# A change to a kernel

A Trainium2 kernel in raw Bass. Each change is traced through the code before it is run; then its result is given, and at the end why.

## The inputs

From the reference program:

~~~python
D_MODEL = 1024
BATCH = 1
SEQ = 512
DEPTH = 2
CTX_LEN = 256
GRID_W = 64
MIX_WIDTH = D_MODEL
GLA_HEADS = 4
GLA_DV = MIX_WIDTH // 2 // GLA_HEADS
GLA_DK = GLA_DV // 2
GLA_RANK = 16
GLA_TAU = 16.0
GLA_CHUNK = 64
GLA_K_W = GLA_HEADS * GLA_DK
GLA_V_W = GLA_HEADS * GLA_DV
FOURIER_GROUPS = 4
FOURIER_WIDTH = MIX_WIDTH // 4
CONV_GROUPS = 4
CONV_WIDTH = MIX_WIDTH - GLA_V_W - FOURIER_WIDTH
CONV_K = 3
FFN_HIDDEN = -(-8 * D_MODEL // (3 * 256)) * 256
RMS_EPS = 1e-6
N_MOD = 6
STATE_COLS = GLA_K_W + GLA_V_W + 2 * GLA_RANK
IN_COLS = STATE_COLS + GLA_K_W + GLA_V_W + FOURIER_WIDTH + 3 * CONV_WIDTH
STATE_SPLITS = [GLA_K_W, GLA_K_W + GLA_V_W, GLA_K_W + GLA_V_W + GLA_RANK]
kernel_name = "hybrid_gla_fourier_conv_dit_block"
_drawn_inputs = setup_inputs
def setup_inputs(seed: int = 0) -> dict:
    key = jax.random.key(seed)
    ks = jax.random.split(key, 24)
    f32 = jnp.float32
    D = D_MODEL
    def nrm(k, shape, scale):
        return jax.random.normal(k, shape, f32) * scale
    def gain(k, shape):
        return 1.0 + 0.05 * jax.random.normal(k, shape, f32)
    return {
        "x": nrm(ks[0], (BATCH, SEQ, D), 1.0),
        "c": nrm(ks[1], (BATCH, D), 1.0),
        "ctx": nrm(ks[2], (BATCH, CTX_LEN, D), 1.0),
        "c_ctx": nrm(ks[3], (D,), 1.0),
        "w_mod": nrm(ks[4], (DEPTH, D, N_MOD * D), 0.5 * D ** -0.5),
        "b_mod": nrm(ks[5], (DEPTH, N_MOD * D), 0.02),
        "g_mix_pre": gain(ks[6], (DEPTH, D)),
        "g_mix_post": gain(ks[7], (DEPTH, D)),
        "g_ffn_pre": gain(ks[8], (DEPTH, D)),
        "g_ffn_post": gain(ks[9], (DEPTH, D)),
        "w_in": nrm(ks[10], (DEPTH, D, IN_COLS), D ** -0.5),
        "w_dec_f": nrm(ks[11], (DEPTH, GLA_RANK, GLA_K_W), GLA_RANK ** -0.5),
        "b_dec_f": nrm(ks[12], (DEPTH, GLA_K_W), 0.1),
        "w_dec_b": nrm(ks[13], (DEPTH, GLA_RANK, GLA_K_W), GLA_RANK ** -0.5),
        "b_dec_b": nrm(ks[14], (DEPTH, GLA_K_W), 0.1),
        "gla_norm_w": gain(ks[15], (DEPTH, GLA_V_W)),
        "conv_w": nrm(ks[16], (DEPTH, CONV_K, CONV_WIDTH), CONV_K ** -0.5),
        "conv_b": nrm(ks[17], (DEPTH, CONV_WIDTH), 0.02),
        "w_out": nrm(ks[18], (DEPTH, MIX_WIDTH, D), MIX_WIDTH ** -0.5),
        "w_ffn_in": nrm(ks[19], (DEPTH, D, 2 * FFN_HIDDEN), D ** -0.5),
        "w_ffn_out": nrm(ks[20], (DEPTH, FFN_HIDDEN, D), FFN_HIDDEN ** -0.5),
    }
def setup_inputs(seed=0):
    import zlib
    import numpy as np
    out = dict(_drawn_inputs(seed))
    spreads = {}
    factors = {'ctx': 2.79,
     'c_ctx': 4.06,
     'g_mix_post': 3.214,
     'g_ffn_post': 3.18,
     'b_dec_f': 4.914,
     'b_dec_b': 4.862,
     'gla_norm_w': 5.357,
     'conv_b': 8.0}
    for name, (base, spread) in spreads.items():
        noise = np.random.default_rng([zlib.crc32(name.encode()), seed]).standard_normal(out[name].shape)
        drawn = base * np.exp(spread * noise) if base else spread * noise
        out[name] = __import__('jax').numpy.asarray(drawn.astype(out[name].dtype))
    for name, factor in factors.items():
        out[name] = (out[name] * factor).astype(out[name].dtype)
    return out
~~~

## The kernel

This version passes the check below. Parts that the changes do not touch are left out, as marked.

~~~python
import itertools
from contextlib import ExitStack
import numpy as np
import concourse.bass as bass
from concourse import mybir
from concourse.alu_op_type import AluOpType as ALU
F32 = mybir.dt.float32
F32R = mybir.dt.float32r
I32 = mybir.dt.int32
ACT = mybir.ActivationFunctionType
P = 128
DEPTH, D, SEQ, CTX = 2, 1024, 512, 256
TOK = SEQ + CTX
KT = D // P
# ... lines 15 to 17 left out
BLOCKS = (8, 8, 6)
# ... lines 19 to 31 left out
RAW, RING = 2, 4
# ... lines 33 to 45 left out
def fast_pairs(b):
    first = sum(BLOCKS[:b])
    return range(max(first, FAST), first + BLOCKS[b])
def normal_pairs(L, b):
    first = sum(BLOCKS[:b])
    return range(first, min(first + BLOCKS[b], FAST) if L == 0 else first + BLOCKS[b])
def tiles_of(L):
    return (4, 5, 0, 1, 2, 3) if L == 0 else (0, 1, 2, 3)
def build_order():
    modk = lambda L, g, ks: order.extend(("modk", L, g, k) for k in ks)
    order = [("pos", 0)]
    order += [("sq", 0, 0, 0, k) for k in range(KT)] + [("rstd", 0, 0, 0)]
    modk(0, 0, range(KT // 2))
    order += [("sq", 0, 0, 1, k) for k in range(KT)] + [("rstd", 0, 0, 1)]
    modk(0, 0, range(KT // 2, KT))
    order += [("mturn", 0, 0)]
    order += [("nrm", 0, 0, s, k) for s in range(2) for k in range(KT)]
    order += [("head", -1, 1, j, s) for s in range(2) for j in range(2)]
    def tail(L, w):
        nxt = (L, 1) if w == 0 else (L + 1, 0)
        more = nxt[0] < DEPTH
        late = lambda m: order.append(("late", L, w, m))
        piece = lambda *ks: modk(1, w, () if w else ks)
        def steps(kind, s, ks):
            if kind == "res":
# ... lines 71 to 76 stand in the diff
            if (L, w) == (0, 0) or m < RING:
                order.append(("ahead", L, w, m))
        if L == 0:
            late(0)
            order.append(("mean", L, w, 0))
            late(1)
            ahead(0)
            take(0)
            steps("res", 0, (0, 1))
            take(1)
            for i in range(3):
                late(2 + i)
                if not w or i == 0:
                    ahead(1 + i)
                steps("sq", 0, ((0,), (1, 2), (3, 4))[i])
                piece(2 + i)
# ... lines 93 to 129 stand in the diff
            steps("nrm", 1, range(KT))
            piece(7)
            order.append(("head", L, w, 0, 1))
            if not w:
                order.append(("mturn", 1, w))
            order.append(("head", L, w, 1, 1))
        else:
            late(0)
            order.append(("mean", L, w, 0))
            late(1)
            take(0)
            steps("res", 0, (0, 1))
            take(1)
            if more:
                ahead(0)
            for i in range(4):
                if more and i == 3:
                    steps("sq", 0, (5, 6, 7))
                late(2 + i)
                if i < 3:
                    steps("sq", 0, ((0,), (1, 2), (3, 4))[i])
# ... lines 151 to 172 stand in the diff
                order.extend(("head", L, w, j, 1) for j in range(4))
            else:
                late(6)
                take(6)
                order.append(("send", 0))
                late(7)
                take(7)
                order.append(("mean", L, w, 1))
                steps("res", 1, (0, 2, 4, 6, 1, 3, 5, 7))
                order.append(("send", 1))
    for L in range(DEPTH):
        z, t, s, d = list(range(TT_ALL)), list(range(6)), list(range(12)), list(range(12))
        m = list(range(2 * KT, 6 * KT))
        for x, (name, j, _) in enumerate(W_IN):
            order.append(("proj", L, x))
            if 1 <= x <= 3:
                order.append(("z", L, z.pop(0)))
                order.append(("z", L, z.pop(0)))
# ... lines 191 to 199 left out
            if x == max(DOTS[L]):
                order.extend(("mcoef", L, i) for i in range(2, 5 if L else 6))
# ... lines 202 to 229 left out
        first = 0
# ... lines 231 to 235 left out
        for b, nb in enumerate(BLOCKS):
            if normal_pairs(L, b):
                order.append(("ffn_in", L, b, first))
# ... lines 239 to 245 left out
            first += nb
# ... lines 247 to 249 left out
def chunks_of(e):
    kind, L = e[0], e[1]
# ... lines 252 to 264 left out
    if kind == "ffn_out":
        first = sum(BLOCKS[:e[2]])
        return [("fout", L, m, first, BLOCKS[e[2]]) for m in range(KT)]
    return []
def tokens(L, name=None):
# ... lines 270 to 274 left out
def parts(e):
    both = e[1] == 0 or (e[0] in ("sq", "rstd", "nrm") and e[2] == 0)
    return [(0, SEQ, 0), (SEQ, TOK, 1)] if both else [(0, SEQ // 2, 0), (SEQ // 2, SEQ, 0)]
def sums_before(L, w):
    return KT * (4 * L + 2 * w)
def span(e):
    return parts(e)[e[3]]
FOUR_UNITS = ("N1", "N0", "G0", "G1")
FULL = ("z", "turn", "suffix", "dstate", "four", "gate", "score", "o", "msq", "mean")
class Plan:
    def __init__(self):
        self.n0, self.full, self.before, self.acc = {}, {}, {}, {}
        n, used, kinds, copies, acc = 0, dict.fromkeys(("A0", "A1", "N0", "N1", "G0", "G1"), 0), {}, {}, 0
        g = 0
        for e in ORDER:
# ... lines 290 to 301 left out
            elif kind in ("z", "turn", "four"):
                if kind == "turn":
                    units = ["G0", "G1"]
                elif kind == "four":
                    units = [FOUR_UNITS[tiles_of(L).index(e[2]) % 4]]
# ... lines 307 to 338 left out
            elif kind == "mean" or kind == "sq" and e[4] == 0:
                units = ["G0" if kind == "sq" and e[1:4] == (1, 1, 1) else "G1" if kind == "sq" and e[3] == 0 else f"N{e[3]}"]
# ... lines 341 to 351 left out
    def tile_turn(L, tt):
        return tiles_of(L).index(tt) % 2
PLAN = Plan()
PIECES = [e for e in ORDER if e[0] == "modk"]
PIECE = {e: i for i, e in enumerate(PIECES)}
# ... lines 357 to 361 left out
LOW_V = (0, 3, 5, 7)
SQ, NRM, RES = ({e: i + 1 for i, e in enumerate(x for x in ORDER if x[0] == kind)} for kind in ("sq", "nrm", "res"))
# ... lines 364 to 367 left out
LOWS = {e: i + 1 for own in (True, False)
        for i, e in enumerate(x for x in ORDER if x[0] == "nrm" and (x[4] in LOW_V) == own)}
# ... lines 370 to 382 left out
KEPT = {n + RING + j: (L, j) for (L, _), n in TWICE.items() for j in range(4)}
# ... lines 384 to 386 left out
def piece_before(p):
    if PIECES[p][1:3] == (1, 0) and PIECES[p][3] < 2:
        return PLAN.n0[("proj", 0, 19)] + RAW + RING - 1
    if PIECES[p][1:] == (1, 0, 7):
        return PLAN.n0[("late", 0, 0, 0)] + 11
    return PLAN.n0[PIECES[p - 2]] + RAW + RING - 1
def tile_before(t):
    L = TILES[t][1]
    if t - (L0_TILES if L else 0) < SLOTS:
        return PLAN.n0[("proj", 1, 0)] + RING if L else PLAN.n0[("proj", 0, 1)] + RAW + RING - 1
    return PLAN.n0[TILES[t - SLOTS]] + RAW + RING
def bass_hybrid_block(nc: bass.Bass, stream, pairs, modw, modv, vecs, xT, pos_row, pos_col, cols, wdec, masks, mats, wide, x_keep, out):
    with ExitStack() as ctx:
# ... lines 400 to 403 left out
        first = ExitStack()
        with first:
            raw0 = sb("raw0", [P, KT - 2, MW], stack=first)
        h_hi = sb("h_hi", [P, KT, TOK], F32R)
        h_lo = sb("h_lo", [P, KT, TOK], F32R)
        raw = sb("raw", [P, RAW, 1024])
# ... lines 410 to 479 left out
            S = sb("S", [P, 2, 12, 2, DV], stack=mix)
# ... lines 481 to 499 left out
        A = [ps("A0", 1024), ps("A1", 1024)]
        N = ps("N", 1024)
        G = [ps("G0", 512), ps("G1", 512)]
# ... lines 503 to 506 left out
        raw_in = [sem(f"raw_in{j}") for j in range(RAW)]
# ... lines 508 to 525 left out
        haff_ready, hhi_ready = sem("haff_ready"), sem("hhi_ready")
        yn_ready, rstd_copied, half_done = sem("yn_ready"), sem("rstd_copied"), sem("half_done")
        hlo_ready_p, hlo_ready_v = sem("hlo_ready_p"), sem("hlo_ready_v")
# ... lines 529 to 532 left out
        t_sum, t_hi, t_lo, t1_moved, h_whole = sem("t_sum"), sem("t_hi"), sem("t_lo"), sem("t1_moved"), sem("h_whole")
# ... lines 534 to 536 left out
        def col(L, at, n=1):
            return par[:, L * PCOLS + at:L * PCOLS + at + n]
        def turn(L, tt):
            return tiles_of(L).index(tt) % 2
        def nth(L, tt):
            return 6 * L + tiles_of(L).index(tt)
        def chunk_at(n):
            if n in KEPT:
                own, j = KEPT[n]
                if own == 0 and j >= 2:
# ... lines 547 to 565 left out
        def proj(L, name, j):
            return ("proj", L, [w[:2] for w in W_IN].index((name, j)))
        def h_wait(eng, L, w, s, k):
            e = ("nrm", L, w, s, k)
            eng.wait_ge(hlo_ready_v if k in LOW_V else hlo_ready_p, LOWS[e])
# ... lines 571 to 573 left out
        def sum_bank(e):
            at = PLAN.before[e if e[0] == "mean" else ("sq",) + e[1:4] + (0,)][0][0]
# ... lines 576 to 588 left out
        affine = {k: (N[:, 0:SEQ], A[1][:, 0:SEQ])[i % 2] for i, k in enumerate(LOW_V)}
        def affine_at(e):
            t0, t1, _ = span(e)
            return affine[e[4]][:, 0:t1 - t0] if ("rstd",) + e[1:4] in IN_PSUM and e[4] in LOW_V else y[:, e[4], t0:t1]
# ... lines 593 to 661 left out
        def got(q, pos):
            return 2 * q + READ_ACT.index(pos) + 1
        def summed(q, pos):
            return 5 * q + READ_DVE.index(pos) + 1
# ... lines 666 to 669 left out
        def _(sp):
# ... lines 671 to 711 left out
            for n in range(N_CHUNKS):
# ... lines 713 to 730 left out
                if n == RAW:
# ... lines 732 to 735 left out
                if n >= RAW:
                    sp.wait_ge(lo_done, n - RAW + 1)
                sp.dma_start(raw[:, n % RAW, 0:WIDTH[n]], stream[n, :, 0:WIDTH[n]]).then_inc(raw_in[n % RAW], 16)
                if n == RING - 1:
                    sp.dma_start(wd[:, :], wdec[:, 0, :]).then_inc(wd_in, 16)
                    for dst, src in ((mask, masks), (mat, mats), (chan, wide[:, 0:256]), (one_v, wide[:, 384:512])):
                        sp.dma_start(dst[:], src).then_inc(consts_in, 16)
        @block.gpsimd
        def _(pool):
            done = [0]
            pool.wait_ge(coef_step, 1)
            def low(n, i=None):
# ... lines 748 to 750 left out
                pool.tensor_tensor(lo, like_chunk(n, raw[:, n % RAW, 0:WIDTH[n]]), hi.bitcast(F32),
                                   ALU.subtract).then_inc(lo_done, 1)
            def low_until(end):
                while done[0] < end:
                    n = done[0]
                    same = next((m for m in range(n, end) if WIDTH[m] != WIDTH[n] or (m in KEPT) != (n in KEPT)), end)
                    rounds = (same - n) // 4
                    if rounds > 1:
                        with pool.Fori(0, rounds, 1) as i:
                            for j in range(4):
                                low(n + j, i)
                        n += 4 * rounds
                    for m in range(n, same):
                        low(m)
                    done[0] = same
            for e in ORDER:
                if e[0] == "res" and e in YN:
                    low_until(N_CHUNKS)
                    k, (t0, t1, _) = e[4], span(e)
                    pool.wait_ge(rstd_copied, 1)
                    pool.tensor_tensor(y[:, k, t0:t1], y[:, k, t0:t1], rstd[:, t0:t1], ALU.mult).then_inc(yn_ready, 1)
                if e[0] == "fold":
                    low_until(PLAN.n0[("wout", e[1])])
                    T = tokens(e[1])
                    for ch in range(2):
                        pool.wait_ge(four_hi, 2 * e[1] + ch + 1)
                        pool.tensor_tensor(h_lo[:, 4 + ch, 0:T], fy[:, ch, 0:T], h_hi[:, 4 + ch, 0:T].bitcast(F32),
                                           ALU.subtract).then_inc(four_lo, 1)
                if e[0] == "fast":
                    low_until(n_out(e[2]))
                    for pair in fast_pairs(e[2]):
                        q = pair - FAST
                        for pos in LOW_P:
                            lo = f_weight(w_lo, q, pos)
                            src = A_raw(q, *WHOLE[pos]) if pos in WHOLE else ring_f(q, pos)
                            pool.wait_ge(f_hi, 7 * q + pos + 1)
                            if pos == 2:
# ... lines 788 to 794 stand in the diff
                                       ALU.subtract).then_inc(hlo_ready_p, 1)
            low_until(N_CHUNKS)
        @block.tensor
        def _(pe):
            def unit_free(e):
                for u, before in PLAN.before[e]:
                    if before:
                        pe.wait_ge(free[u], before)
            def split_matmul(dst, n, ranges, k, src, first, last):
                (wh, wl), (hi, lo) = k_tile(n, k), src
                for a, b, p in ((wh, hi, 0), (wh, lo, 1), (wl, hi, 2)):
                    for t0, t1, at in ranges:
# ... lines 807 to 814 stand in the diff
                    m = split_matmul(dst, n, ranges, k, src, i == 0, i == K - 1)
                return m
            def modulate(e):
                _, L, g, k = e
                p, dst = PIECE[e], G[0]
                unit_free(e)
                if p == 0:
                    pe.wait_ge(csil_ready, 1)
                pe.wait_ge(*piece_in(p))
                for j in range(4):
                    mm = pe.matmul(dst[32 * j:32 * j + 32, 0:512], csil[:, k, :], piece_at(p)[:, 512 * j:512 * j + 512],
                                   start=(k == 0), stop=(k == KT - 1))
                mm.then_inc(mod_used, 1)
            def own_part(e, s):
                t0, t1, _ = parts(e)[s]
                return [(t0, t1, t0)]
            H = (h_hi, h_lo)
            for e in ORDER:
                kind, L = e[0], e[1]
                n0 = PLAN.n0[e]
                if kind == "modk":
                    modulate(e)
                elif kind == "mturn":
                    if MTURN[e] == 1:
                        pe.wait_ge(ident_in, 16)
                    pe.wait_ge(mrow_ready, MTURN[e])
                    for b in range(4):
                        mm = pe.transpose(G[0][:, b * P:(b + 1) * P], mrow[:, b * P:(b + 1) * P], ident[:, :])
                    mm.then_inc(mod_turned, 1)
                elif kind == "proj":
                    name, j, _ = W_IN[e[2]]
                    if e[2] < 2:
                        continue
                    unit_free(e)
# ... lines 849 to 870 stand in the diff
                    n = TWICE[e[1:3]] + e[3] if e[1:3] in TWICE else n0
                    lo_wait(pe, n)
                    src, K = (H, KT) if e[2] == 0 else ((g_hi, g_lo), BLOCKS[2])
                    dst = A[e[3] % 2][:, SEQ // 2:] if L else A[e[3] % 2]
                    if e == ("late", 1, 0, 0):
                        pe.wait_ge(ylo_ready, 6 + len(tiles_of(1)))
                    project(dst, n, own_part(e, 1), src, K=K).then_inc(chunk_used, 1)
                elif kind == "z":
                    tt = e[2]
                    unit_free(e)
                    read_out(pe, proj(L, "lr", 0))
                    pe.wait_ge(lr_ones, L + 1)
                    pe.wait_ge(wd_in, 16 * (L + 1))
                    rows = slice(64 * (tt % 2), 64 * (tt % 2) + 33)
                    pe.matmul(unit_of(e), lrT[rows, tt * P:(tt + 1) * P], wd[rows, :],
                              start=True, stop=True).then_inc(full["z"], 1)
                elif kind == "turn":
                    unit_free(e)
# ... lines 889 to 929 left out
                elif kind == "dft":
# ... lines 931 to 936 left out
                    ab = [t[:, 0:4, :].rearrange("p a b -> p (a b)") for t in H]
# ... lines 938 to 940 left out
                    for ch in range(2):
                        for a, tt in enumerate(tts):
                            for part in range(2):
                                at = 512 * part + (HALF_SEQ if ctx_part else 0)
                                dst = A[ch][:, at:at + w]
                                lhs = [t[:, tt * 512 + ch * 256 + part * P:tt * 512 + ch * 256 + (part + 1) * P] for t in ab]
                                o = (2 * a + part) * w
                                first = a == 0 if ctx_part else e[2] == 0
                                last = a == 1 if ctx_part else e[2] == 3
                                for p, (l, r) in enumerate(((lhs[0], w_hi), (lhs[0], w_lo), (lhs[1], w_hi))):
                                    m = pe.matmul(dst, l, r[:, s, o:o + w], start=(first and p == 0), stop=(last and p == 2))
# ... lines 952 to 999 left out
                elif kind == "wout":
                    pe.wait_ge(four_lo, 2 * (L + 1))
                    pe.wait_ge(conv_ready, 2 * (L + 1))
                    def ready(k):
                        if k == 0:
                            pe.wait_ge(ylo_ready, 6 * L + (2 if L else 6))
                    if L:
                        for j in range(KT):
                            lo_wait(pe, n0 + j)
                            pe.wait_ge(free[f"A{j % 2}"], PLAN.acc[e][j % 2] + j // 2)
                            project(A[j % 2], n0 + j, own_part(e, 0), H, ready=ready, first=4).then_inc(half_done, 1)
                        continue
                    with pe.Fori(0, KT // 4, 1) as i:
                        for j in range(4):
                            pe.wait_ge(lo_done, 4 * i + (n0 + j + 1))
                            pe.wait_ge(free[f"A{j % 2}"], 2 * i + (PLAN.acc[e][j % 2] + j // 2))
                            project(A[j % 2], n0 + j, own_part(e, 0), H, ready=ready, first=4).then_inc(chunk_used, 1)
                elif kind == "ffn_in":
                    first = 4 if e[2] == 0 else 0
                    def ffn_chunk(j, i=None):
                        pe.wait_ge(lo_done, (0 if i is None else 4 * i) + (n0 + j + 1))
                        pe.wait_ge(free[f"A{j % 2}"], (0 if i is None else 2 * i) + (PLAN.acc[e][j % 2] + j // 2))
                        project(A[j % 2], n0 + j, in_banks(tokens(L)), H).then_inc(chunk_used, 1)
                    for j in range(4 if L else 2, first):
                        ffn_chunk(j)
                    with pe.Fori(0, (2 * len(normal_pairs(L, e[2])) - first) // 4, 1) as i:
                        for j in range(first, first + 4):
                            ffn_chunk(j, i)
                elif kind == "fast":
                    moving = [h_block(0, 0), h_block(1, 0), t_block(2), h_block(0, 1), t_block(3), h_block(1, 1), t_block(4)]
                    def product(q, pos):
# ... lines 1031 to 1039 left out
                        dst = bank(q, pos)
                        if pos in LOW_S:
                            pe.wait_ge(f_lo_v, 2 * q + LOW_S.index(pos) + 1)
                        else:
                            pe.wait_ge(f_lo, 5 * q + LOW_P.index(pos) + 1)
                        wh, wl, (hi, lo) = f_weight(w_hi, q, pos), f_weight(w_lo, q, pos), moving[pos]
                        for k in range(4):
                            cols = slice(k * P, (k + 1) * P)
                            for a, b, p in ((wh, hi, 0), (wh, lo, 1), (wl, hi, 2)):
                                m = pe.matmul(dst, a[:, cols], b[:, k, :], start=(k == 0 and p == 0),
# ... lines 1050 to 1059 left out
                elif kind == "ffn_out":
                    last = 1 + HID * L + sum(BLOCKS[:e[2] + 1])
                    pe.wait_ge(g_ready, last - 1)
                    ranges = in_banks(tokens(L)) if e[2] < 2 else own_part(e, 0)
                    def ready(k):
                        if k == BLOCKS[e[2]] - 1:
                            pe.wait_ge(g_ready, last)
                    def out_chunk(j, i=None):
# ... lines 1068 to 1073 left out
                        project(A[j % 2], n0 + j, ranges, (g_hi, g_lo), K=BLOCKS[e[2]],
                                ready=ready).then_inc(half_done if e[2] == 2 else chunk_used, 1)
# ... lines 1076 to 1092 left out
                elif kind == "sq":
# ... lines 1094 to 1101 left out
        def _(act):
            steps = [0]
            def link(ins):
                steps[0] += 1
                ins.then_inc(act_step, 1)
                act.wait_ge(act_step, steps[0])
            def high(n, i=None, per=4, width=None):
                if n >= N_CHUNKS:
                    return
                r = 16 * (n // RAW + 1)
                act.wait_ge(raw_in[n % RAW], r if i is None else (16 * per // RAW) * i + r)
                width = width or (WIDTH[n] if i is None else 1024)
                src = raw[:, n % RAW, 0:width]
                if n in KEPT:
                    act.activation(chunk_at(n)[0], like_chunk(n, src), ACT.Copy).then_inc(hi_done, 1)
                    return
                if n >= RING:
                    before = replaced(n) + 1
                    act.wait_ge(chunk_used, before if i is None else per * i + before)
                act.activation(w_hi[:, n % RING, 0:width], src, ACT.Copy).then_inc(hi_done, 1)
# ... lines 1122 to 1153 left out
            def fast_pair(b, q, last):
# ... lines 1155 to 1168 left out
                if last:
                    high(n_out(b))
# ... lines 1171 to 1178 left out
                if last:
                    high(n_out(b) + 1)
# ... lines 1181 to 1187 left out
                if last:
                    high(n_out(b) + 2)
# ... lines 1190 to 1192 left out
                if last:
                    act.wait_ge(f_lo, 5 * (q + 1))
                    act.wait_ge(sums_ready, 4 * (q + 1))
                    high(n_out(b) + 3)
# ... lines 1197 to 1200 left out
            for e in ORDER:
# ... lines 1202 to 1210 left out
                elif e == ("mturn", 0, 0):
                    for j in range(RAW):
                        high(j)
                elif kind == "proj":
                    name, j, _ = W_IN[e[2]]
                    T = tokens(L, name)
# ... lines 1217 to 1224 left out
                    if name == "u":
                        high(n0 + RING)
# ... lines 1227 to 1229 left out
                    if name == "lr":
# ... lines 1231 to 1233 left out
                        high(n0 + RING)
                        act.preload_act_table_set(LN_SET)
                        continue
                    dst = {"k": kT[:, j % 2, 0:T], "v": (vst if j < 2 else cgz)[:, j % 2, 0:T], "q": qT[:, j % 2, 0:T],
                           "f": uF[:, j % 2, 0:T], "c": cgz[:, j % 2, 0:T], "b": bg[:, j % 2, 0:T], "r": r_s[:, j, 0:T]}[name]
                    src = src[:, 0:T]
                    if e[2] > 1:
                        dst, src = by_bank(dst, T), out_banks(PLAN.acc[e], T)
                    if name == "r":
                        m = act.activation(dst, src, ACT.Silu)
                    else:
                        m = act.activation(dst, src, ACT.Copy, scale=DK ** -0.5 if name == "q" else 1.0)
                    m.then_inc(free[f"A{PLAN.acc[e]}"], 1)
                    if not (L == 0 and 1 <= e[2] <= 3):
                        high(n0 + RING)
                    if (name, j) == ("r", 3):
                        act.preload_act_table_set(LN_SET)
                elif kind == "z":
# ... lines 1252 to 1256 left out
                    if L == 0 and e[2] % 2:
                        high(n0 - 1 + RING)
                elif kind == "turn":
                    j = e[2]
                    act.wait_ge(full["turn"], PLAN.full[e])
                    dst = ktok[:, :, j * P:(j + 1) * P] if j < 2 else vtok[:, :, (j - 2) * P:(j - 1) * P]
                    for half, (a, b) in enumerate(((0, 4), (4, 6))):
                        m = act.activation(dst[:, a:b, :], G[half][:, 0:(b - a) * P].rearrange("p (a b) -> p a b", b=P), ACT.Copy)
                        m.then_inc(free[f"G{half}"], 1)
                elif kind == "suffix":
                    g, tt = STEPS[e[2]]
                    act.wait_ge(full["suffix"], PLAN.full[e])
                    act.activation(eu[:, g, :], N[:, 512:512 + KW], ACT.Exp)
                    m = act.activation(dec[:, e[2], :], N[:, 768:772], ACT.Exp)
                    m.then_inc(free["N1"], 1)
                elif kind == "four":
                    tt = e[2]
                    act.wait_ge(full["four"], PLAN.full[e])
                    ab = h_hi[:, 0:4, :].rearrange("p a b -> p (a b)")
                    act.activation(ab[:, tt * 512:(tt + 1) * 512], unit_of(e), ACT.Copy).then_inc(ab_hi, 1)
                elif kind == "dft":
                    if chunk_kind(n0 + RING) == "dft":
                        high(n0 + RING)
                    if e[2] == 0:
                        for j in range(2):
# ... lines 1282 to 1289 stand in the diff
                        m.then_inc(free["A0"], 1)
                elif kind == "fold":
                    for ch in range(2):
                        act.wait_ge(four_f, 2 * L + ch + 1)
                        act.activation(h_hi[:, 4 + ch, 0:tokens(L)], fy[:, ch, 0:tokens(L)], ACT.Copy).then_inc(four_hi, 1)
                elif kind == "gate":
                    tt, g = e[2], e[3]
                    b = turn(L, tt)
                    act.wait_ge(full["gate"], PLAN.full[e])
                    src = G[g][:, :].rearrange("p (r w t) -> p r w t", r=2, w=2)
                    if nth(L, tt) - 6 * L >= 2:
                        act.wait_ge(full["o"], 6 * L + tiles_of(L).index(tt) - 1)
                    elif tiles_of(L).index(tt) == 0:
                        read_out(act, ("dstate", L, 11))
                        act.wait_ge(conv_f, 2 * (L + 1))
                    act.activation(E[:, b, 0, g, :, :], src[:, :, 1, :], ACT.Exp)
                    act.activation(E[:, b, 2, g, :, :], src[:, :, 1, :], ACT.Exp, scale=-1.0)
                    m = act.activation(E[:, b, 1, g, :, :], src[:, :, 0, :], ACT.Exp)
                    m.then_inc(free[f"G{g}"], 1)
                elif kind == "o":
                    b = turn(L, e[2])
                    act.wait_ge(full["o"], PLAN.full[e])
                    if tiles_of(L).index(e[2]) >= 1:
# ... lines 1313 to 1319 stand in the diff
                    q = nth(L, e[2])
                    act.wait_ge(full["msq"], PLAN.full[e])
                    if tiles_of(L).index(e[2]) >= 2:
                        act.wait_ge(ylo_ready, q - 1)
                    flat = rb[:, b, :, :].rearrange("p (q r) t -> p q (r t)", q=2)
                    link(act.activation(flat, o_all(b, 1), ACT.Ln, bias=eps[:, 0:1]))
                    act.activation(flat, flat, ACT.Exp, scale=-0.5).then_inc(orstd_ready, 1)
                    act.wait_ge(yg_ready, q + 1)
                    act.activation(y_all(h_hi, e[2]), rb[:, b, :, :].rearrange("p (q r) t -> p q r t", q=2), ACT.Copy).then_inc(yhi_ready, 1)
                elif kind == "wout":
# ... lines 1330 to 1343 stand in the diff
                            high(n0 + j + RING, i)
                elif kind == "ffn_in" and L == 0:
                    act.preload_act_table_set("silu_and_others")
                    for q in range(FAST):
                        c = n0 + 2 * q
                        if q < 2:
                            high(c + RING)
                        elif q == 2:
                            first_hi(0, 0)
                        act.wait_ge(chunk_used, c + 1)
                        act.wait_ge(g_ready, q + 1)
                        gate, a_out = (by_bank(sil[:, 0:TOK], TOK), out_banks(0, TOK)) if q else (sil[:, 0:TOK], A[0][:, 0:TOK])
                        act.activation(gate, a_out, ACT.Silu).then_inc(free["A0"], 1)
                        if q == 0:
                            act.wait_ge(hlo_ready_v, LOWS[("nrm", 0, 1, 1, LOW_V[-1])])
                            for k in LOW_V:
                                for t0, t1, v in segments(TOK)[1:]:
                                    act.activation(y[:, k, t0:t1], y[:, k, t0:t1], ACT.Identity,
                                                   bias=coef[:, 0, 3, k, v:v + 1]).then_inc(h_whole, 1)
                        if q < 2:
                            high(c + 1 + RING)
# ... lines 1365 to 1376 left out
                elif kind == "ffn_in":
# ... lines 1378 to 1381 left out
                    def gate_pair(q, i=None):
                        c, at = n0 + 2 * q, 0 if i is None else i
                        high(c + RING, i)
                        act.wait_ge(chunk_used, 4 * at + (c + 1))
                        act.wait_ge(g_ready, 2 * at + (p0 + q + 1))
                        own = 512 * q if i is None else 0
                        act.activation(sil[:, 0:T], A[0][:, own:own + T], ACT.Silu).then_inc(free["A0"], 1)
                        high(c + 1 + RING, i)
# ... lines 1390 to 1392 left out
                    first = 2 if e[2] == 0 else 0
                    for q in range(first):
                        gate_pair(q)
                    with act.Fori(0, (nb - first) // 2, 1) as i:
                        for q in range(first, first + 2):
                            gate_pair(q, i)
                elif kind == "ffn_out" and n0 + KT + RING > N_CHUNKS:
                    for j in range(RING):
                        high(n0 + j + RING)
                elif kind == "ffn_out" and L == 0 and e[2] < 2:
                    for j in range(4):
                        high(n0 + j + RING)
                    for j in range(4):
                        first_hi(e[2] + 1, j)
                elif kind == "ffn_out" and L == 0:
                    act.wait_ge(f_used, 7 * (HID - FAST))
                    for j in range(RING):
# ... lines 1410 to 1413 left out
                        high(n0 + j + RING)
                elif kind == "ffn_out":
                    with act.Fori(0, KT // 4, 1) as i:
                        for j in range(4):
                            high(n0 + j + RING, i, width=WIDTH[n0] if e[2] == 2 else None)
                elif kind == "ahead":
                    high(TWICE[e[1:3]] + KT + e[3] if e[1:3] in TWICE else PLAN.n0[("late",) + e[1:]] + RING)
# ... lines 1421 to 1425 left out
                elif kind == "sq":
                    s, k = e[3:]
                    t0, t1, _ = span(e)
                    first = e[1] == 0 and e[2] == 0
                    if first and s:
                        act.wait_ge(ctx_in, 16)
                    act.wait_ge(xnew_ready, k + 1 if first else KT + RES[before_pre(e)])
# ... lines 1433 to 1437 left out
                elif kind == "rstd":
                    act.wait_ge(sq_used, SQ[("sq",) + e[1:] + (KT - 1,)])
                    normalise(e, ("sq",) + e[1:] + (0,))
                elif kind == "nrm":
                    k, (t0, t1, v) = e[4], span(e)
                    act.wait_ge(haff_ready, NRM[e])
                    dst = h_hi if k in LOW_V else y
                    m = act.activation(dst[:, k, t0:t1], affine_at(e), ACT.Identity, bias=coef[:, L, 3 * e[2], k, v:v + 1])
                    if k not in LOW_V:
# ... lines 1447 to 1449 left out
                    if e[1:4] == (0, 1, 0) and k in LOW_V:
                        act.activation(y[:, k, t0:t1], affine_at(e), ACT.Identity,
                                       bias=coef[:, L, 3, k, v:v + 1]).then_inc(h_whole, 1)
                elif e == ("head", -1, 1, 0, 0):
                    for j in range(RAW, RING):
                        high(j)
                elif kind == "keep":
                    s = e[2]
                    t0, t1, _ = parts(("nrm", L, 0))[s]
# ... lines 1459 to 1461 left out
                elif kind == "send":
                    s = e[1]
                    t0, t1, _ = parts(("res", 1, 1))[s]
# ... lines 1465 to 1470 left out
        def _(dve):
            steps = [0]
            def link(ins):
                steps[0] += 1
                ins.then_inc(dve_step, 1)
                dve.wait_ge(dve_step, steps[0])
# ... lines 1477 to 1578 left out
            for e in ORDER:
# ... lines 1580 to 1618 left out
                elif kind == "proj":
                    name, j, _ = W_IN[e[2]]
                    T = tokens(L, name)
# ... lines 1622 to 1681 left out
                elif kind == "four":
                    tt = e[2]
                    q = 6 * L + tiles_of(L).index(tt)
# ... lines 1685 to 1688 left out
                elif kind == "dft":
                    T = tokens(L)
# ... lines 1691 to 1695 left out
                elif kind == "halves":
                    dve.wait_ge(chunk_used, PLAN.n0[("dft", L, 3 if L else 4)] + 1)
                    for dst, src in halves_of(L, 1):
                        m = dve.tensor_copy(dst, src)
# ... lines 1700 to 1713 left out
                elif kind == "gate":
                    tt, g = e[2], e[3]
                    b = turn(L, tt)
                    if tiles_of(L).index(tt) == 0 and g == 0:
# ... lines 1718 to 1726 left out
                elif kind == "score":
                    b = turn(L, e[2])
                    dve.wait_ge(full["score"], PLAN.full[e])
                    if tiles_of(L).index(e[2]) >= 2:
                        dve.wait_ge(full["o"], nth(L, e[2]) - 1)
                    own = mask[:, :, :].rearrange("p g (o t) -> p g o t", o=1).to_broadcast([P, 2, 2, P])
                    for hp in range(2):
                        scores = N[:, hp * 512:hp * 512 + 512].rearrange("p (g r t) -> p g r t", g=2, r=2)
                        dve.copy_predicated(Pm[:, b, hp, :, :, :], own, scores).then_inc(free[f"N{hp}"], 1)
# ... lines 1736 to 1758 left out
                elif kind in ("wout", "ffn_out"):
                    last = kind == "wout" or e[2] == 2
                    add = kind == "ffn_out" and e[2] > 0
                    t0, t1, _ = parts(e)[0] if last else (0, tokens(L), 0)
# ... lines 1763 to 1767 left out
                    def evict(j, i=None):
                        ym = y[:, j:j + 1, t0:t1] if i is None else y[:, bass.ds(4 * i + j, 1), t0:t1]
                        src = A[j % 2][:, t0:t1].rearrange("p (a t) -> p a t", a=1)
                        if last and (L or kind == "ffn_out"):
                            dve.wait_ge(half_done, KT * list(TWICE).index((L, int(kind == "ffn_out"))) + j + 1)
# ... lines 1773 to 1794 left out
                elif kind == "take":
                    w, m = e[2:]
                    t0, t1, _ = parts(e)[1]
# ... lines 1798 to 1818 left out
                elif kind == "ffn_in" and L == 0:
                    for q in range(FAST):
# ... lines 1821 to 1831 left out
                        if q == 0:
                            dve.wait_ge(hhi_ready, NRM[("nrm", 0, 1, 1, KT - 1)])
                            dve.wait_ge(h_whole, 2 * len(LOW_V))
# ... lines 1835 to 1850 left out
                elif kind == "ffn_in":
                    T, nb = tokens(L), BLOCKS[e[2]]
                    p0 = HID * L + e[3]
                    def gate_pair(q, i=None):
# ... lines 1855 to 1857 left out
                        own = 512 * q if i is None else 0
                        dve.tensor_tensor(sil[:, 0:T], sil[:, 0:T], A[1][:, own:own + T], ALU.mult).then_inc(free["A1"], 1)
# ... lines 1860 to 1863 left out
                    first = 2 if e[2] == 0 else 0
                    for q in range(first):
                        gate_pair(q)
                    with dve.Fori(0, (nb - first) // 2, 1) as i:
                        for q in range(first, first + 2):
# ... lines 1869 to 1883 left out
                            marked(free["N1"])
                    else:
                        if e in YN:
                            dve.wait_ge(yn_ready, YN[e])
                        else:
                            link(dve.tensor_tensor(y[:, k, t0:t1], y[:, k, t0:t1], rstd[:, t0:t1], ALU.mult))
                        dve.scalar_tensor_tensor(x[:, k, t0:t1], y[:, k, t0:t1], gate, x[:, k, t0:t1], ALU.mult,
                                                 ALU.add).then_inc(xnew_ready, 1)
                elif kind == "nrm":
                    w, s, k = e[2:]
                    t0, t1, v = span(e)
                    if k == 0:
                        dve.wait_ge(rstd_ready, RSTD[("rstd", L, w, s)])
                    at = ("rstd", L, w, s)
                    if e[1:4] == (0, 1, 0) and k in LOW_V[2:]:
                        dve.wait_ge(h_whole, LOW_V.index(k) - 1)
                    dve.scalar_tensor_tensor(affine_at(e), x[:, k, t0:t1], coef[:, L, 3 * w + 1, k, v:v + 1],
                                             rstd_at(at), ALU.mult, ALU.mult).then_inc(haff_ready, 1)
# ... lines 1902 to 1909 stand in the diff
                    if k == KT - 1 and at in IN_PSUM:
                        if e[1:4] == (0, 1, 0):
                            dve.wait_ge(h_whole, 3)
                        marked(free["G1"])
                        before = ("mean", L, w - 1, 0) if w else ("mean", L - 1, 1, 0)
                        if before in IN_PSUM:
                            marked(free["N0"])
def stream_layout(a):
    out = np.zeros((N_CHUNKS, P, 1024), np.float32)
    ang = lambda n: 2 * np.pi * (np.outer(np.arange(n), np.arange(n)) % n) / n
    dft = {}
    for n in (SEQ, CTX):
        s = 1.0 / np.sqrt(n * 64.0)
        dft[n] = (np.cos(ang(n)) * s, -np.sin(ang(n)) * s)
    def tile(w, k0, K, m):
        return w[k0 * P:(k0 + K) * P, m:m + P].reshape(K, P, -1).transpose(1, 0, 2)
    for e in ORDER:
        for i, c in enumerate(chunks_of(e)):
            dst = out[PLAN.n0[e] + i]
            if c[0] == "dft":
                n, tts, h = (SEQ, (c[1],), HALF_SEQ) if c[1] < 4 else (CTX, (0, 1), HALF_CTX)
                for i, (s, q) in enumerate(itertools.product(tts, range(2))):
                    dst[:, i * h:(i + 1) * h] = dft[n][q][s * P:(s + 1) * P, 0:h]
# ... lines 1933 to 1935 left out
            k0, K = (c[3], c[4]) if c[0] == "fout" else (0, KT)
            m = c[2] if c[0] == "in" else c[2] * P
            dst[:, 0:K * P] = tile(w, k0, K, m).reshape(P, K * P)
            if c[0] == "in" and c[2] == C_LR:
                both = dst.reshape(P, KT, P)
# ... lines 1941 to 1949 left out
def mod_layout(a):
    out = np.zeros((len(PIECES), P, 4, 4, P), np.float32)
    for (_, L, g, k), dst in zip(PIECES, out):
        w = a["w_mod"][L][k * P:(k + 1) * P, MW * g:MW * (g + 1)].reshape(P, 4, 4, P)
        dst[...] = w.transpose(0, 2, 1, 3)
# ... lines 1955 to 1962 left out
    before, after = same & (s_ <= t_), same & (s_ >= t_)
# ... lines 1964 to 1992 left out
    for L in range(DEPTH):
# ... lines 1994 to 1997 left out
    for L in range(DEPTH):
# ... lines 1999 to 2025 left out
~~~

## The check

Each version is built for the chip and then run in the instruction-level simulator with its race detector on. The run must end, and the outputs must be finite and agree with the reference within bounds. A version can fail by a data race, a semaphore race, a deadlock, NaN or inf, wrong values, a read of memory that it has not written, or a refusal by the build. The simulator fills memory that was never written with NaN and refuses most reads of bytes that still belong to an earlier tile.

## Change 1, to the kernel above

~~~diff
--- before.py
+++ after.py
@@ -71,6 +71,8 @@
                 order.extend(("res", L, w, s, k) for k in ks)
             elif more:
                 order.extend((kind,) + nxt + (s, k) for k in ks)
+        def head(j, s, a, b):
+            order.append(("head", L, w, j, s, a, b))
         def take(m):
             order.append(("take", L, w, m))
         def ahead(m):
@@ -93,37 +95,42 @@
                 steps("res", 0, (2 * i + 2, 2 * i + 3))
                 take(2 + i)
             if w:
-                ahead(2)
-                ahead(3)
                 steps("sq", 0, (5,))
                 late(5)
                 steps("sq", 0, (6, 7))
+                ahead(2)
+                take(5)
             else:
+                ahead(4)
                 steps("sq", 0, (5, 6, 7))
                 late(5)
-            take(5)
             order.append(("rstd",) + nxt + (0,))
             if w:
                 order.append(("keep", 1, 0))
-            ahead(4)
             late(6)
-            ahead(5)
-            steps("nrm", 0, range(3))
+            steps("nrm", 0, range(2))
+            if not w:
+                take(5)
+            steps("nrm", 0, (2,))
             late(7)
-            ahead(6)
+            ahead(3 if w else 5)
             take(6)
             piece(5)
             steps("nrm", 0, (3, 4))
             take(7)
+            ahead(6)
+            head(0, 0, 0, 5)
             steps("nrm", 0, (5, 6))
             order.append(("mean", L, w, 1))
             steps("nrm", 0, (7,))
             ahead(7)
-            order.append(("head", L, w, 0, 0))
+            head(0, 0, 5, KT)
             piece(6)
             steps("res", 1, range(KT))
-            order.append(("head", L, w, 1, 0))
-            steps("sq", 1, range(KT))
+            head(1, 0, 0, 5)
+            steps("sq", 1, range(4))
+            head(1, 0, 5, KT)
+            steps("sq", 1, range(4, KT))
             if w:
                 order.append(("keep", 1, 1))
             order.append(("rstd",) + nxt + (1,))
@@ -151,22 +158,29 @@
                     if more:
                         ahead(1 + i)
                     steps("res", 0, (2 * i + 2, 2 * i + 3))
-                take(2 + i)
+                if i < 3 or not more:
+                    take(2 + i)
             if more:
                 order.append(("rstd",) + nxt + (0,))
                 late(6)
-                steps("nrm", 0, range(3))
+                steps("nrm", 0, range(2))
+                take(5)
+                steps("nrm", 0, (2,))
                 late(7)
                 take(6)
                 steps("nrm", 0, (3, 4))
                 take(7)
+                head(0, 0, 0, 5)
                 steps("nrm", 0, (5, 6))
                 order.append(("mean", L, w, 1))
                 steps("nrm", 0, (7,))
-                order.extend((("head", L, w, 0, 0), ("head", L, w, 1, 0)))
+                head(0, 0, 5, KT)
+                order.append(("head", L, w, 1, 0))
                 steps("res", 1, range(KT))
-                order.append(("head", L, w, 2, 0))
-                steps("sq", 1, range(KT))
+                head(2, 0, 0, 5)
+                steps("sq", 1, range(4))
+                head(2, 0, 5, KT)
+                steps("sq", 1, range(4, KT))
                 order.append(("rstd",) + nxt + (1,))
                 order.append(("head", L, w, 3, 0))
                 steps("nrm", 1, range(KT))
@@ -788,7 +802,8 @@
                                 pool.wait_ge(sums_ready, 4 * q + 4)
                             pool.tensor_tensor(lo, src, f_weight(w_hi, q, pos).bitcast(F32), ALU.subtract).then_inc(f_lo, 1)
                 if e[0] == "nrm" and e[4] not in LOW_V:
-                    low_until(PLAN.n0[e] + (RAW if PLAN.n0[e] == 0 else RING if e[1] else RING - 1))
+                    asked = RAW if PLAN.n0[e] == 0 else RING if e[1] else RING - 1
+                    low_until(PLAN.n0[e] + asked - (e[1:4] == (0, 1, 0) and e[4] <= 4 or e[1:4] == (1, 0, 0) and e[4] <= 2))
                     k, (t0, t1, _) = e[4], span(e)
                     pool.wait_ge(hhi_ready, NRM[e])
                     pool.tensor_tensor(h_lo[:, k, t0:t1], y[:, k, t0:t1], h_hi[:, k, t0:t1].bitcast(F32),
@@ -807,8 +822,8 @@
                         m = pe.matmul(dst[:, at:at + t1 - t0], a, b[:, k, t0:t1], start=(first and p == 0),
                                       stop=(last and p == 2))
                 return m
-            def project(dst, n, ranges, src, K=KT, ready=None, first=0):
-                for i in range(K):
+            def project(dst, n, ranges, src, K=KT, ready=None, first=0, own=None):
+                for i in own or range(K):
                     k = (first + i) % K
                     if ready:
                         ready(k)
@@ -849,22 +864,23 @@
                     lo_wait(pe, n0)
                     project(A[PLAN.acc[e]], n0, in_banks(tokens(L, name)), H).then_inc(chunk_used, 1)
                 elif kind == "head":
-                    w, j, s = e[2:]
+                    w, j, s = e[2:5]
+                    ks = range(*e[5:]) if e[5:] else range(KT)
                     to = ("ffn_in", L, 0, 0) if w == 0 else ("proj", L + 1, j)
                     n = PLAN.n0[to] + (j if w == 0 else 0)
                     own = slice(512 * (j // 2), 1024)
                     pre = (L, 1) if w == 0 else (L + 1, 0)
                     dst = A[j % 2][:, own] if w == 0 else A[PLAN.acc[to]]
-                    if s == 0:
+                    if s == 0 and ks[0] == 0:
                         if w == 0:
                             pe.wait_ge(free[f"A{j % 2}"], PLAN.acc[to][j % 2])
                         else:
                             unit_free(to)
                         lo_wait(pe, n)
-                    if e == ("head", 0, 0, 1, 0):
+                    if e[:5] == ("head", 0, 0, 1, 0) and ks[0] == 0:
                         pe.wait_ge(h_whole, len(LOW_V))
-                    m = project(dst, n, own_part(("nrm",) + pre, s), H, ready=lambda k: h_wait(pe, *pre, s, k))
-                    if s == len(parts(("nrm",) + pre)) - 1:
+                    m = project(dst, n, own_part(("nrm",) + pre, s), H, ready=lambda k: h_wait(pe, *pre, s, k), own=ks)
+                    if ks[-1] == KT - 1 and s == len(parts(("nrm",) + pre)) - 1:
                         m.then_inc(chunk_used, 1)
                 elif kind == "late":
                     unit_free(e)
@@ -1282,8 +1298,6 @@
                             act.wait_ge(conv_f, 2 * L + j + 1)
                             act.activation(h_hi[:, 6 + j, 0:tokens(L)], bg[:, j, 0:tokens(L)], ACT.Copy).then_inc(conv_hi, 1)
                     if e[2] == (3 if L else 4):
-                        if L:
-                            high(n0 + 1)
                         act.wait_ge(chunk_used, n0 + 1)
                         for dst, src in halves_of(L, 0):
                             m = act.activation(dst, src, ACT.Copy)
@@ -1313,7 +1327,7 @@
                         act.wait_ge(full["msq"], nth(L, e[2]))
                     act.activation(osq[:, :].rearrange("p (q r) -> p q r", q=2), o_all(b, 0), ACT.Square).then_inc(osq_ready, 1)
                     at = tiles_of(L).index(e[2])
-                    for j in (((), (0,), (1,), (2,), (3,), ()) if L == 0 else ((1,), (2,), (3,), (4,)))[at]:
+                    for j in (((), (0,), (1,), (2,), (3,), ()) if L == 0 else ((), (0,), (1,), (2,)))[at]:
                         high(PLAN.n0[("wout", L)] + j)
                 elif kind == "msq":
                     b = turn(L, e[2])
@@ -1330,14 +1344,14 @@
                     if L == 0:
                         act.wait_ge(full["z"], PLAN.full[("z", 0, TT_ALL - 1)])
                         act.dma_start(wd[:, :], wdec[:, 1, :]).then_inc(wd_in, 16)
-                    if L:
-                        high(n0 + RING + 1)
+                    for j in range(3, 6) if L else ():
+                        high(n0 + j)
                     act.wait_ge(ylo_ready, 6 * L + len(tiles_of(L)))
+                    for j in range(6, 8) if L else ():
+                        high(n0 + j)
                     for k in range(0, KT, 4):
                         act.dma_start(x[:, k:k + 4, 0:tokens(L)], x_keep[:, k:k + 4, 0:tokens(L)]).then_inc(x_back, 16)
                     if L:
-                        for j in range(2, 4):
-                            high(n0 + RING + j)
                         continue
                     with act.Fori(0, KT // 4, 1) as i:
                         for j in range(4):
@@ -1902,8 +1916,6 @@
                     for j in ((k - 1, k) if k == KT - 1 else (k - 1,)):
                         if j in LOW_V:
                             dve.wait_ge(hhi_ready, NRM[("nrm", L, w, s, j)])
-                            if e[1:4] == (0, 1, 0):
-                                dve.wait_ge(h_whole, LOW_V.index(j) + 1)
                             dve.scalar_tensor_tensor(h_lo[:, j, t0:t1], affine_at(e[:4] + (j,)), coef[:, L, 3 * w, j, v:v + 1],
                                                      h_hi[:, j, t0:t1].bitcast(F32), ALU.add,
                                                      ALU.subtract).then_inc(hlo_ready_v, 1)
~~~

### Trace

1. Hunks in order.
- `head(j, s, a, b)` helper: emits 7-tuple head events.
- `tail`, L = 0: moves `ahead`, `take(5)`, and splits heads into k 0..4 and 5..7 around `mean`/`sq` work. Touches A0, A1, the w_hi ring, `chunk_used`.
- `tail`, L = 1: `take(5)` moves behind nrm 1; heads 0 and 2 are split.
- gpsimd: `low_until` asks for one chunk less for some `nrm` events.
- `project`: new `own` range of k.
- PE head: `ks`, the first-part waits, the last-part increment.
- ACT `dft`, `o`, `wout` for L = 1: the `high` calls move.
- DVE `nrm`: `dve.wait_ge(h_whole, LOW_V.index(j) + 1)` for (0,1,0) goes away.

2. Is every `ahead` still issued once? For L=0, w=0: 0, 1, 2, 3 (1..3 from the loop), then 4, then `ahead(3 if w else 5)` = 5, then 6, 7. For w=1: 0, 1, 2, 3; calls with m of 4 or more are dropped by `(L, w) == (0, 0) or m < RING`. Eight and four, as before.

3. Does gpsimd now wait for a chunk that ACT loads only after gpsimd's own step? Let l be n0 of late 0 in w=0. `ahead(m)` is `high(l+m+4)`. At nrm k=1,2, seven lates have gone, so n0 = l+7 and asked = 3; `low_until(l+7+3-1)` ends with chunk l+8, which is `ahead(4)`, already issued. At k=4, n0 = l+8, giving last chunk l+9, which is `ahead(5)`, issued after late 7. At k=6 nothing is subtracted: last chunk l+10, `ahead(6)`, issued before nrm 5. Consistent.

4. Same for (1,0,0), whose tail is L=0, w=1. There the base is TWICE + 8 and asked = 4. At k=1,2 the request ends with `ahead(2)`; at k=4 with `ahead(3)`, placed after late 7 and before nrm 3. For (1,1,0) the aheads precede every nrm. The subtraction parses as `asked - (A and B or C and D)`, a bool of 0 or 1, so no cycle arises here.

5. Can the moved take(5) block? PE late 6 writes A0's upper part and needs take(4); late 7 writes A1 and needs take(5). DVE reaches take(5) after nrm 1, which waits only for ACT's high part of k=0. ACT issues nrm 0 and 1 without needing late 7. `ahead(4)` needs a late that PE has already issued. The chain moves.

6. Heads. For head (0,0,0,0), `ks` = 0..4, then 5..7. In `project`, `i == 0` starts and `i == K - 1` = 7 stops; with `first=0`, k = i, so start falls only in the first part and stop in the last. The condition `s == 0 and ks[0] == 0` takes the free and lo waits once. `chunk_used` increments only when `ks[-1] == 7` and on the last s; s=1 heads are 5-tuples with all k, so one increment remains. Between the two parts the PE runs `mean` or `sq`, whose sum banks are N or G, not A0, so the open accumulation keeps its bits. In L = 0 the late columns are 512..767 of A, another bank than the head's 0..511. `own or range(K)` gets a nonempty range. The slice `e[2:5]` suits both tuple lengths, and ACT's `("head", -1, 1, 0, 0)` is untouched. How `Plan` treats a head is left out.

7. L=1 wout chunks. Before: chunk 0 in dft, 1..4 in `o`, 5..7 in wout. After: `o` gives 0, 1, 2 at indices 1..3; wout gives 3, 4, 5 before the `ylo_ready` wait and 6, 7 after it. All eight appear in ascending order. Chunk 3 replaces the last dft chunk, which was used long before. Chunks 4..7 are the KEPT ones; their addresses are left out. PE's wout needs chunk 0 first, and the ACT calls before `ylo_ready` depend on no wout product beyond those already reachable. Nothing printed closes into a cycle.

8. The removed wait. Where is `affine_at` for (0,1,0)? It is PSUM if `("rstd",0,1,0)` is in IN_PSUM, else y. That set is left out, but were it y, ACT's second activation would write `y + bias` in place, and DVE, after the old wait, would add the bias a second time. The passing version excludes that. So LOW_V k=0,5 sit in `N[:, 0:512]` and k=3,7 in `A[1][:, 0:512]`, one bank each.

9. What does ACT do for k=0? First `activation(dst[:, k, t0:t1], affine_at(e), ...)` into h_hi, increasing hhi_ready. Then it issues `activation(y[:, k, t0:t1], affine_at(e), ...)`, a second read of the same N bank, increasing h_whole. DVE computes nrm 1's affine, then waits only for hhi_ready at nrm 0's count and runs `scalar_tensor_tensor(h_lo..., affine_at(...j))`, a read of that same bank and all four quadrants.

10. Does another wait order these reads? `h_whole, LOW_V.index(k) - 1` stands before the affine write of k=5 (value 1) and k=7 (value 2), after the low read of k=0 and k=3 respectively. `h_whole, 3` stands at k=7, after its low read. PE's `h_whole, 4` guards only the overwrite of A1. These cover overwriting, so values remain right, but none covers ACT's second read against DVE's low read. With k=0: hhi_ready rises at the end of the first activation, exactly when ACT's second read starts; DVE is released by the same event. The pair repeats for k=3 in A1, k=5 in N, k=7 in A1.

11. Is a read against a read harmful? The Trainium skill's "PSUM — Partial Sum Buffer" page says ScalarE and VectorE reading one bank × quadrant at once raise PSUM_COLLISION, reads against reads included, and return wrong data. ACT and DVE are separate queues, so no issue order helps. Before the change, `h_whole` 1, 2, 3, 4 separated exactly these pairs.

12. L=1 `wout` and the split heads show no fault. The single finding is the unordered ACT/DVE access of one PSUM bank at nrm (0,1,0), first at k=0. The remaining doubt is whether the check reports two reads; the data itself would stay correct otherwise. The forecast is a bank conflict.

Verdict before the run: it fails with a data race (chance of passing: 30 in 100).

### Result

The version failed with a data race.

~~~text
PsumBankConflict: PSUM bank conflict (core 0): DVE READ(N) and the earlier Activation READ(N) both use PSUM bank 4, partitions 0-31, and nothing orders them: the earlier instruction is Activation instruction #249 and engine DVE is only synchronized with Activation instructions through #248.
Prior Instruction I-10147 : ACT Activation out=[dt.float32@y_set:[[6144, 128], [1, 512]]] in=[dt.float32@N_set:[[1024, 128], [1, 512]], dt.float32@coef_set+48:[[192, 128], [1, 1]], 1, 0] func=ActivationFunctionType.Identity  update:S[h_whole]++1
Current Instruction I-12473 : DVE TensorScalarPtr wait:S[hhi_ready]>=17 out=[dt.float32r@h_lo_set:[[6144, 128], [1, 512]]] in=[dt.float32@N_set:[[1024, 128], [1, 512]], dt.float32@coef_set+48:[[192, 128], [1, 1]], dt.float32@h_hi_set:[[6144, 128], [1, 512]]] op0=AluOpType.add reverse0=False op1=AluOpType.subtract reverse1=False apply_transpose=False is_tensor_scalar_addr=False is_scalar_tensor_tensor=True is_tensor_tensor_scan=False negate_second_output=False  update:S[hlo_ready_v]++1
~~~

## Trying a fix

Steps 8 to 11 found this fault: ACT instruction #249, the `h_whole` activation reading N, against the DVE read released at `S[hhi_ready]>=17`, in PSUM bank 4. DVE is synchronized only through #248. The repair restores the wait on `h_whole` before each low read, because no other printed wait covers all four.

~~~diff
--- before.py
+++ after.py
@@ -1917,4 +1917,6 @@
                         if j in LOW_V:
                             dve.wait_ge(hhi_ready, NRM[("nrm", L, w, s, j)])
+                            if e[1:4] == (0, 1, 0):
+                                dve.wait_ge(h_whole, LOW_V.index(j) + 1)
                             dve.scalar_tensor_tensor(h_lo[:, j, t0:t1], affine_at(e[:4] + (j,)), coef[:, L, 3 * w, j, v:v + 1],
                                                      h_hi[:, j, t0:t1].bitcast(F32), ALU.add,
~~~

The wait orders each DVE low read after ACT's second read of the same bank, for k = 0, 3, 5 and 7. ACT raises `h_whole` without needing that low read, so no cycle forms. The count `LOW_V.index(j) + 1` matches the passing version. The risk lies in the rest of the change: the split heads, the moved `ahead` and `high` calls, and the left-out `Plan` lines may hide a second fault. Chance of passing: 77 in 100.

The patched version passed the check.

The pass confirms that the restored wait cures the fault: each of the four low reads now follows ACT's second read of the same bank. The patched version was not run on a chip. It gives up the overlap of those reads and takes back this one hunk of the change. The split heads and the moved `ahead`, `take` and `high` calls stay and passed together; no run tested them alone. No other place to mend shows.

## Why change 1 failed

The rule that decides the case is the checker's: an unordered pair of accesses by two engines to one PSUM bank and quadrant is refused, even two reads. The Trainium skill's "PSUM — Partial Sum Buffer" page makes it a chip rule too: ScalarE and VectorE reads that overlap on one bank × quadrant raise the collision error and mostly return wrong data. Before the change, `dve.wait_ge(h_whole, LOW_V.index(j) + 1)` protected these reads.

The trace in hindsight. The forecast was right. Steps 9 and 10 decided it: the second ACT read of N after `hhi_ready`, and the finding that no other `h_whole` wait orders ACT's second read of a k before DVE's low read of the same k. Step 11 supplied the read-against-read rule. Step 10's "so values remain right" and step 12's "the data itself would stay correct otherwise" are false for a chip on which the two reads overlap: the waits named there prevent only an early overwrite, and by step 11's rule colliding reads return wrong data.

The result settles the doubt in step 12 about whether the check reports two reads, and confirms step 8's inference, made without the left-out `IN_PSUM`, that the k=0 operand is in N. Steps 3, 4 and 7 used chunk numbers whose `Plan` and `TWICE` lines are left out, and step 6 left `Plan`'s handling of split heads open. The patched version keeps all those edits and passes the simulator check. The trace named no second fault.

To carry over. When a change drops a wait beside a PSUM read, list every access to that bank and quadrant by the other engines, reads and writes alike, including a second one that comes after the increment on which the remaining wait rests. ScalarE and VectorE reads of one bank and quadrant need ordering even when neither writes.
